# A change to a kernel

A Trainium2 kernel in Tile. Each change is traced through the code before it is run; then its result is given, and at the end why.

## The inputs

From the reference program:

~~~python
D_MODEL = 2048
BATCH = 1
SEQ = 512
DEPTH = 2
HEAD_DIM = 128
RET_HEADS = 6
RET_W = RET_HEADS * HEAD_DIM
RET_CHUNK = 128
DIFF_HEADS = 4
DIFF_QK = HEAD_DIM // 2
DIFF_W = DIFF_HEADS * HEAD_DIM
Q_BLOCK = 128
LRU_W = 768
LRU_BLOCKS = 8
LRU_BW = LRU_W // LRU_BLOCKS
CONV_W = 4
LRU_C = 8.0
D_MIX = RET_W + DIFF_W + LRU_W
SPLIT_SIZES = (RET_W, RET_W, RET_W, RET_W,
               DIFF_W, DIFF_W, DIFF_W, DIFF_W,
               LRU_W, LRU_W)
D_IN = sum(SPLIT_SIZES)
ROPE_THETA = 10000.0
EPS = 1e-6
kernel_name = "hybrid_retention_diffattn_rglru_block"
_drawn_inputs = setup_inputs
def setup_inputs(seed: int = 0) -> dict:
    key = jax.random.key(seed)
    ks = jax.random.split(key, 20)
    f32 = jnp.float32
    x = jax.random.normal(ks[0], (BATCH, SEQ, D_MODEL), f32)
    positions = jnp.broadcast_to(jnp.arange(SEQ, dtype=jnp.int32), (BATCH, SEQ))
    pre_norm_g = 1.0 + 0.05 * jax.random.normal(ks[1], (DEPTH, D_MODEL), f32)
    w_in = jax.random.normal(ks[2], (DEPTH, D_MODEL, D_IN), f32) * (D_MODEL ** -0.5)
    diff_lambda_q1 = 0.1 * jax.random.normal(ks[3], (DEPTH, DIFF_QK), f32)
    diff_lambda_k1 = 0.1 * jax.random.normal(ks[4], (DEPTH, DIFF_QK), f32)
    diff_lambda_q2 = 0.1 * jax.random.normal(ks[5], (DEPTH, DIFF_QK), f32)
    diff_lambda_k2 = 0.1 * jax.random.normal(ks[6], (DEPTH, DIFF_QK), f32)
    diff_subln_g = 1.0 + 0.05 * jax.random.normal(ks[7], (DEPTH, HEAD_DIM), f32)
    lru_conv_w = jax.random.normal(ks[8], (DEPTH, CONV_W, LRU_W), f32) * (CONV_W ** -0.5)
    lru_conv_b = 0.01 * jax.random.normal(ks[9], (DEPTH, LRU_W), f32)
    lru_wa = jax.random.normal(ks[10], (DEPTH, LRU_BLOCKS, LRU_BW, LRU_BW), f32) * (LRU_BW ** -0.5)
    lru_ba = 0.01 * jax.random.normal(ks[11], (DEPTH, LRU_W), f32)
    lru_wx = jax.random.normal(ks[12], (DEPTH, LRU_BLOCKS, LRU_BW, LRU_BW), f32) * (LRU_BW ** -0.5)
    lru_bx = 0.01 * jax.random.normal(ks[13], (DEPTH, LRU_W), f32)
    u = jax.random.uniform(ks[14], (DEPTH, LRU_W), f32, minval=0.9, maxval=0.999)
    s = u ** (1.0 / LRU_C)
    lru_lambda = jnp.log(s) - jnp.log1p(-s)
    w_out = jax.random.normal(ks[15], (DEPTH, D_MIX, D_MODEL), f32) * (D_MIX ** -0.5)
    post_norm_g = 1.0 + 0.05 * jax.random.normal(ks[16], (DEPTH, D_MODEL), f32)
    return {"x": x, "positions": positions, "pre_norm_g": pre_norm_g, "w_in": w_in,
            "diff_lambda_q1": diff_lambda_q1, "diff_lambda_k1": diff_lambda_k1,
            "diff_lambda_q2": diff_lambda_q2, "diff_lambda_k2": diff_lambda_k2,
            "diff_subln_g": diff_subln_g, "lru_conv_w": lru_conv_w, "lru_conv_b": lru_conv_b,
            "lru_wa": lru_wa, "lru_ba": lru_ba, "lru_wx": lru_wx, "lru_bx": lru_bx,
            "lru_lambda": lru_lambda, "w_out": w_out, "post_norm_g": post_norm_g}
def setup_inputs(seed=0):
    import zlib
    import numpy as np
    out = dict(_drawn_inputs(seed))
    spreads = {}
    factors = {'lru_ba': 49.682, 'lru_bx': 29.224}
    for name, (base, spread) in spreads.items():
        noise = np.random.default_rng([zlib.crc32(name.encode()), seed]).standard_normal(out[name].shape)
        drawn = base * np.exp(spread * noise) if base else spread * noise
        out[name] = __import__('jax').numpy.asarray(drawn.astype(out[name].dtype))
    for name, factor in factors.items():
        out[name] = (out[name] * factor).astype(out[name].dtype)
    return out
~~~

## The kernel

This version passes the check below.

~~~python
import math
from collections import deque
from itertools import chain
from contextlib import ExitStack
from fractions import Fraction
import numpy as np
import concourse.bass as bass
import concourse.tile as tile
from concourse import mybir
from concourse._compat import with_exitstack
F32 = mybir.dt.float32
F32R = mybir.dt.float32r
I32 = mybir.dt.int32
BF16 = mybir.dt.bfloat16
AF = mybir.ActivationFunctionType
ALU = mybir.AluOpType
AX = mybir.AxisListType
PSUM = bass.MemoryType.PSUM
DRAM = bass.MemoryType.DRAM
P = 128
DM = 2048
S = 512
DEPTH = 2
NK = DM // P
NT = S // P
D_IN = 6656
D_MIX = 2048
RET_H = 6
DIFF_H = 4
LRU_W = 768
LRU_T = LRU_W // P
BW = 96
EPS = 1e-6
NU = 77
WBUFS = 3
NWARM = 8
XLEAD = {0: 0, 1: 1, 2: 2, 4: 3, 5: 4, 6: 5}
C_RQ, C_RV, C_RG, C_DQ, C_DK, C_DV, C_DG, C_LX = 0, 1536, 2304, 3072, 3584, 4096, 4608, 5120
PP_G, PP_CW, PP_CB, PP_BA, PP_BX, PP_LAM, PP_SUB, PP_SB, PP_N = 0, 16, 40, 46, 52, 58, 64, 65, 69
CP_INV, CP_SGN, CP_KW, CP_KD, CP_G1, CP_G2, CP_N = 0, 1, 2, 8, 14, 20, 26
CM_ID, CM_RET, CM_DIFF, CM_N = 0, 128, 256, 768
_INV_RET = [
    1065353216, 1063071321, 1061099790, 1059396409, 1057924709, 1056341746, 1054144565, 1052246229,
    1050606087, 1049189025, 1047353397, 1045237791, 1043409929, 1041830679, 1040466226, 1038387316,
    1036350251, 1034590252, 1033069632, 1031712886, 1029442674, 1027481237, 1025786578, 1024322413,
    1022704600, 1020518671, 1018630055, 1016998312, 1015588504, 1013719326, 1011614550, 1009796049,
    1008224885, 1006867417, 1004756202, 1002729568, 1000978578, 999465745, 998072996, 995814407,
    993863012, 992177030, 990720361, 989067887, 986893149, 985014201, 983390812, 981988222,
    980085658, 977991660, 976182470, 974619350, 973268833, 971125476, 969109218, 967367195,
    965862107, 964433539, 962186513, 960245111, 958567761, 957118550, 955431585, 953267991,
]
_INV_DIFF = [
    1065353216, 1061157137, 1058010522, 1054337179, 1050798235, 1047712803, 1043732615, 1040747895,
    1036831949, 1033475085, 1030116802, 1026341397, 1023510243, 1019364175, 1016180025, 1012562930,
    1008981770, 1005959600, 1001931932, 998911607, 995049016, 991652109, 988353832, 984533390,
    981668463, 977573004, 974350870, 970790693, 967166816, 964208661, 960132947, 957076594,
]
def _pieces(scale, bits, count):
    rest = Fraction(62831853071795864769252867665590057683943387987502, 10 ** 49) * scale
    unit = Fraction(2) ** int(rest).bit_length()
    out = []
    for _ in range(count):
        unit /= 2 ** bits
        q = rest // unit * unit
        rest -= q
        out.append(float(q))
    return out
class Pass:
    def __init__(self, form, wsrc, kts, banks, act, evac, defer=False):
        self.form, self.wsrc, self.kts = form, wsrc, kts
        self.banks, self.act, self.evac, self.defer = banks, act, evac, defer
@with_exitstack
def tile_hybrid_trunk(ctx, tc, x, xt, pos, ppar, lamqk, w_in, gw, w_out, postg, cp, cm, out):
    nc = tc.nc
    V, A, G, T = nc.vector, nc.scalar, nc.gpsimd, nc.tensor
    ctx.enter_context(tc.manual_schedule(engines={mybir.EngineType.SP}))
    const = ctx.enter_context(tc.tile_pool(name="const", bufs=1))
    up = ctx.enter_context(tc.tile_pool(name="up", bufs=NU))
    wp = ctx.enter_context(tc.tile_pool(name="wp", bufs=WBUFS))
    tp = ctx.enter_context(tc.tile_pool(name="tp", bufs=8))
    pb = ctx.enter_context(tc.tile_pool(name="pb", bufs=4, space=PSUM))
    pm = ctx.enter_context(tc.tile_pool(name="pm", bufs=3, space=PSUM))
    pa = ctx.enter_context(tc.tile_pool(name="pa", bufs=1, space=PSUM))
    dp = ctx.enter_context(tc.tile_pool(name="dp", bufs=1, space=DRAM))
    uid = [0]
    def nm(s):
        uid[0] += 1
        return f"{s}_{uid[0]}"
    def U(s, dt=F32):
        return up.tile([P, S], dt, tag="u", name=nm(s))
    def tiny(s, n):
        t = tp.tile([P, 32], F32, tag="tiny", name=nm(s))
        return t[:, :n]
    def SM(s):
        return pm.tile([P, S], F32, tag="sm", name=nm(s))
    x2 = x.rearrange("b s d -> (b s) d")
    out2 = out.rearrange("b s d -> (b s) d")
    xs = dp.tile([S, DM], F32, name="xs")
    cmt = const.tile([P, CM_N], F32, name="cmt")
    cpt = const.tile([P, CP_N], F32, name="cpt")
    ident = cmt[:, CM_ID:CM_ID + P]
    mret = cmt[:, CM_RET:CM_RET + P]
    pp = []
    for l in range(DEPTH):
        pp.append(const.tile([P, PP_N], F32, name=f"pp{l}"))
    nc.scalar.dma_start(pp[0], ppar[0])
    mhalf = const.tile([P, 8], F32, name="mhalf")
    G.memset(mhalf, -0.5)
    ones = const.tile([P, 1], F32, name="ones")
    G.memset(ones, 1.0)
    A.activation(ones, ones, AF.Identity)
    passes = []
    chunk_list = []
    chunk_tiles = {}
    loaded = [0]
    def load_chunk(i):
        p, c = chunk_list[i]
        raw = wp.tile([P, 2, S], F32, tag="raw", name=nm("raw"))
        hi = wp.tile([P, 2, S], F32R, tag="whi", name=nm("whi"))
        lo = wp.tile([P, 2, S], F32R, tag="wlo", name=nm("wlo"))
        src = p.wsrc[c].rearrange("p (k c) -> p k c", k=2)
        for a, b in (((0, 1), (1, 2)) if i == 0 else ((0, 2),)):
            if i == 0:
                load_xt(a)
            nc.sync.dma_start(raw[:, a:b, :], src[:, a:b, :])
            A.copy(hi[:, a:b, :], raw[:, a:b, :])
            V.tensor_tensor(lo[:, a:b, :], raw[:, a:b, :], hi[:, a:b, :], op=ALU.subtract)
        chunk_tiles[i] = (hi, lo)
    def ensure(i):
        while loaded[0] <= min(i, len(chunk_list) - 1):
            load_chunk(loaded[0])
            loaded[0] += 1
    side = deque()
    def pump(n=1):
        for _ in range(n):
            for g in list(side)[:2]:
                try:
                    next(g)
                except StopIteration:
                    side.remove(g)
    def drain():
        while side:
            pump()
    cbase = [0]
    def run_pass(p):
        nb = len(p.banks)
        ps = {b: pb.tile([P, S], F32, tag="big", name=nm("big")) for b in p.banks}
        nch = len(p.kts) // 2
        base = cbase[0]
        cbase[0] += nch
        cnt = {b: 0 for b in p.banks}
        total = len(p.kts) * 3
        def mm(c, b):
            hi, lo = chunk_tiles[base + c]
            for kk in range(2):
                ah, al = p.act[p.kts[2 * c + kk]]
                for wt, at in ((hi, ah), (hi, al), (lo, ah)):
                    if p.form == "A":
                        lhsT, rhs = wt[:, kk, b * P:(b + 1) * P], at
                    else:
                        lhsT, rhs = at[:, b * P:(b + 1) * P], wt[:, kk, :]
                    T.matmul(ps[b], lhsT=lhsT, rhs=rhs, start=(cnt[b] == 0), stop=(cnt[b] == total - 1))
                    cnt[b] += 1
            if cnt[b] == total:
                p.evac(b, ps[b])
        order = []
        rest = 0
        if p.defer:
            order += [(c, b) for c in range(2) for b in p.banks[:2]]
            order += [(c, b) for b in p.banks[2:] for c in range(2)]
            rest = 2
        tail = nch - (2 if nb == 4 else 3)
        for c in range(rest, tail):
            order += [(c, b) for b in p.banks]
        for b in p.banks:
            order += [(c, b) for c in range(tail, nch)]
        for n, (c, b) in enumerate(order):
            ensure(base + max(c, n // nb) + 2)
            mm(c, b)
            if n % 2 == 1:
                pump()
        for c in range(nch):
            del chunk_tiles[base + c]
    cos_r = const.tile([P, S], F32, name="cos_r")
    sin_r = const.tile([P, S], F32, name="sin_r")
    cos_d = const.tile([P, S], F32, name="cos_d")
    sin_d = const.tile([P, S], F32, name="sin_d")
    magic = 12582912.0
    def tables():
        pi_ = U("posi", I32)
        nc.gpsimd.dma_start(pi_, pos.rearrange("b s -> (b s)").partition_broadcast(P))
        nc.gpsimd.dma_start(cpt, cp)
        nc.gpsimd.dma_start(pp[1], ppar[1])
        r = U("ang")
        V.tensor_copy(r, pi_)
        V.tensor_scalar(r, r, cpt[:, CP_INV:CP_INV + 1], None, op0=ALU.mult)
        yield
        tau = 2.0 * math.pi
        def turns(src, unit):
            k = U("turn")
            V.tensor_scalar(k, src, 1.0 / unit, magic, op0=ALU.mult, op1=ALU.add)
            V.tensor_scalar(k, k, -magic, None, op0=ALU.add)
            return k
        def take(k, piece):
            V.scalar_tensor_tensor(r, k, -piece, r, op0=ALU.mult, op1=ALU.add)
        pA = _pieces(32768, 10, 6)
        pB = _pieces(1, 8, 6)
        pC = _pieces(1, 16, 3)
        k1 = turns(r, tau * 32768)
        take(k1, pA[0])
        take(k1, pA[1])
        yield
        k2 = turns(r, tau)
        take(k2, pB[0])
        take(k2, pB[1])
        take(k1, pA[2])
        yield
        k3 = turns(r, tau)
        take(k3, pC[0])
        take(k2, pB[2])
        take(k1, pA[3])
        yield
        k4 = turns(r, tau)
        take(k4, pC[0])
        take(k4, pC[1])
        take(k3, pC[1])
        yield
        for k, q in ((k2, pB[3]), (k1, pA[4]), (k2, pB[4]), (k1, pA[5]), (k2, pB[5]), (k3, pC[2]), (k4, pC[2])):
            take(k, q)
        lim = 3.1415925
        V.tensor_scalar(r, r, lim, -lim, op0=ALU.min, op1=ALU.max)
        yield
        rc = U("rc")
        V.scalar_tensor_tensor(rc, r, -1.0, r, op0=ALU.mult, op1=ALU.max)
        V.tensor_scalar(rc, rc, -1.0, math.pi / 2, op0=ALU.mult, op1=ALU.add)
        yield
        A.activation(sin_r[0:64, :], r[0:64, :], AF.Sin)
        A.activation(sin_r[64:128, :], r[0:64, :], AF.Sin, scale=-1.0)
        A.activation(cos_r[0:64, :], rc[0:64, :], AF.Sin)
        A.activation(cos_r[64:128, :], rc[0:64, :], AF.Sin)
        yield
        sg = cpt[64:128, CP_SGN:CP_SGN + 1]
        A.activation(sin_d[0:64, :], r[64:128, :], AF.Sin, scale=sg)
        A.activation(sin_d[64:128, :], r[64:128, :], AF.Sin, scale=sg)
        A.activation(cos_d[0:64, :], rc[64:128, :], AF.Sin)
        A.activation(cos_d[64:128, :], rc[64:128, :], AF.Sin)
        yield
    ssx = const.tile([P, NT, 4], F32, name="ssx")
    ssy = const.tile([P, NT, 4], F32, name="ssy")
    rstd = const.tile([P, NT], F32, name="rstd")
    junk = const.tile([P, S], F32, name="junk")
    lamneg = const.tile([P, DEPTH], F32, name="lamneg")
    lruc = const.tile([P, DEPTH, LRU_T], F32, name="lruc")
    subg = const.tile([P, DEPTH], F32, name="subg")
    def rsqrt_mean(dst, src, n, w):
        t = tiny("ms", w)
        V.tensor_scalar(t, src, 1.0 / n, EPS, op0=ALU.mult, op1=ALU.add)
        G.tensor_tensor(dst, t, mhalf[:, :w], op=ALU.pow)
    def layer_params(l):
        lam_init = 0.8 - 0.6 * math.exp(-0.3 * l)
        lq = U("lq")
        nc.gpsimd.dma_start(lq[:, :256], lamqk[l].partition_broadcast(P))
        d = tiny("dots", 2)
        for j in range(2):
            V.tensor_tensor(lq[:, 256 + 64 * j:320 + 64 * j], lq[:, 128 * j:128 * j + 64],
                            lq[:, 128 * j + 64:128 * j + 128], op=ALU.mult)
            V.tensor_reduce(d[:, j:j + 1], lq[:, 256 + 64 * j:320 + 64 * j], op=ALU.add, axis=AX.X)
        yield
        two = tiny("two", 8)
        V.memset(two, 2.0)
        log2e = 1.4426950408889634
        V.tensor_scalar(d, d, log2e, None, op0=ALU.mult)
        e = tiny("e", 2)
        G.tensor_tensor(e, two[:, :2], d, op=ALU.pow)
        yield
        V.tensor_tensor(lamneg[:, l:l + 1], e[:, 1:2], e[:, 0:1], op=ALU.subtract)
        V.tensor_scalar(lamneg[:, l:l + 1], lamneg[:, l:l + 1], -lam_init, None, op0=ALU.add)
        V.tensor_scalar(subg[:, l:l + 1], pp[l][:, PP_SUB:PP_SUB + 1], 1.0 - lam_init, None, op0=ALU.mult)
        lam = pp[l][:, PP_LAM:PP_LAM + LRU_T]
        na = tiny("na", LRU_T)
        V.tensor_scalar(na, lam, -1.0, None, op0=ALU.mult)
        V.tensor_tensor(na, na, lam, op=ALU.min)
        V.tensor_scalar(na, na, log2e, None, op0=ALU.mult)
        u = tiny("u", LRU_T)
        G.tensor_tensor(u, two[:, :LRU_T], na, op=ALU.pow)
        yield
        den = tiny("den", LRU_T)
        V.tensor_scalar(den, u, 2.0, None, op0=ALU.add)
        V.reciprocal(den, den)
        V.tensor_tensor(u, u, den, op=ALU.mult)
        s2 = tiny("s2", LRU_T)
        V.tensor_tensor(s2, u, u, op=ALU.mult)
        acc = tiny("acc", LRU_T)
        V.tensor_scalar(acc, s2, 1.0 / 19, 1.0 / 17, op0=ALU.mult, op1=ALU.add)
        for n in (15, 13, 11, 9, 7, 5, 3, 1):
            V.tensor_tensor(acc, acc, s2, op=ALU.mult)
            V.tensor_scalar(acc, acc, 1.0 / n, None, op0=ALU.add)
        V.tensor_tensor(acc, acc, u, op=ALU.mult)
        mn = tiny("mn", LRU_T)
        V.tensor_scalar(mn, lam, 0.0, None, op0=ALU.min)
        V.scalar_tensor_tensor(acc, acc, -2.0, mn, op0=ALU.mult, op1=ALU.add)
        V.tensor_scalar(lruc[:, l, :], acc, 8.0, None, op0=ALU.mult)
        yield
    def layer_rstd(st):
        ss = tiny("ss", NT)
        V.tensor_reduce(ss, ssx, op=ALU.add, axis=AX.X)
        rsqrt_mean(rstd, ss, DM, NT)
        yield
        ps = SM("rsb")
        for tb in range(NT):
            rb = tp.tile([P, P], F32, tag="rb", name=nm("rb"), bufs=2)
            V.tensor_copy(rb, rstd[:, tb:tb + 1].to_broadcast([P, P]))
            T.transpose(ps[:, tb * P:(tb + 1) * P], rb, ident)
        st["rsb"] = U("rsb")
        V.tensor_copy(st["rsb"], ps)
        yield
    def rope(st, raw, dst, key, kind):
        t2 = U("rt2")
        if kind == "ret":
            V.tensor_tensor(t2[64:128, :], raw[0:64, :], sin_r[0:64, :], op=ALU.mult)
            V.tensor_tensor(t2[0:64, :], raw[64:128, :], sin_r[64:128, :], op=ALU.mult)
            G.tensor_tensor(raw, raw, cos_r, op=ALU.mult)
        else:
            for a, b in ((0, 32), (32, 0), (64, 96), (96, 64)):
                V.tensor_tensor(t2[b:b + 32, :], raw[a:a + 32, :], sin_d[a:a + 32, :], op=ALU.mult)
            G.tensor_tensor(raw, raw, cos_d, op=ALU.mult)
        G.tensor_tensor(raw, raw, t2, op=ALU.add)
        dst[key] = raw
        yield
    def evac_rope(st, ps, dst, key, kind):
        raw = U("qk")
        V.tensor_tensor(raw, ps, st["rsb"], op=ALU.mult)
        side.append(rope(st, raw, dst, key, kind))
    def diff_attention(l, st):
        dq, dk, dv = st["dq"], st["dk"], st["dv"]
        st["dod"] = {}
        units = [(i, h) for i in range(NT) for h in range(DIFF_H)]
        s0s, s1s, wts, accs, pws = {}, {}, {}, {}, {}
        def stage_a(i, h):
            n = (i + 1) * P
            if h == 0:
                s0s[i] = tiny("s0", 4)
                s1s[i] = tiny("s1", 4)
            mx = tiny("mx", 2)
            prob = []
            sc = []
            for c in range(2):
                ps = SM("sc")
                sc.append(ps)
                T.matmul(ps[:, :n], lhsT=dq[h][c * 64:(c + 1) * 64, i * P:(i + 1) * P],
                         rhs=dk[h][c * 64:(c + 1) * 64, :n], start=True, stop=True)
            for c in range(2):
                V.tensor_tensor_reduce(out=sc[c][:, :n], in0=sc[c][:, :n],
                                       in1=cmt[:, CM_DIFF + S - n:CM_DIFF + S], scale=1.0, scalar=-3e38,
                                       op0=ALU.add, op1=ALU.max, accum_out=mx[:, c:c + 1])
            V.tensor_scalar(mx, mx, -0.125, None, op0=ALU.mult)
            for c, sums in ((0, s0s[i]), (1, s1s[i])):
                p = U("pr")
                A.activation(p[:, :n], sc[c][:, :n], AF.Exp, bias=mx[:, c:c + 1], scale=0.125,
                             accum_out=sums[:, h:h + 1])
                prob.append(p)
            cc = tiny("cc", 1)
            V.reciprocal(cc, s1s[i][:, h:h + 1])
            V.scalar_tensor_tensor(cc, cc, lamneg[:, l:l + 1], s0s[i][:, h:h + 1], op0=ALU.mult, op1=ALU.mult)
            V.scalar_tensor_tensor(prob[0][:, :n], prob[1][:, :n], cc, prob[0][:, :n], op0=ALU.mult, op1=ALU.add)
            pws[i, h] = prob[0]
        def stage_b(i, h):
            n = (i + 1) * P
            w = pws.pop((i, h))
            ps = SM("wT")
            for kb in range(i + 1):
                T.transpose(ps[:, kb * P:(kb + 1) * P], w[:, kb * P:(kb + 1) * P], ident)
            wt = U("wT")
            A.copy(wt[:, :n], ps[:, :n])
            wts[i, h] = wt
        def stage_c(i, h):
            if h == 0:
                accs[i] = pa.tile([P, S], F32, tag="acc", name=nm("acc"))
            wt = wts.pop((i, h))
            for kb in range(i + 1):
                T.matmul(accs[i][:, h * P:(h + 1) * P], lhsT=wt[:, kb * P:(kb + 1) * P],
                         rhs=dv[kb][:, h * P:(h + 1) * P], start=(kb == 0), stop=(kb == i))
            if h == DIFF_H - 1:
                o = U("dod")
                V.tensor_copy(o, accs[i])
                sq = U("dsq")
                A.activation(sq, accs[i], AF.Square)
                ss = tiny("dss", 4)
                V.tensor_reduce(ss, sq.rearrange("p (h e) -> p h e", h=DIFF_H), op=ALU.add, axis=AX.X)
                r0 = tiny("r0", 4)
                V.reciprocal(r0, s0s[i])
                V.tensor_tensor(ss, ss, r0, op=ALU.mult)
                V.tensor_tensor(ss, ss, r0, op=ALU.mult)
                f = tiny("df", 4)
                rsqrt_mean(f, ss, P, 4)
                V.tensor_tensor(f, f, r0, op=ALU.mult)
                o3 = o.rearrange("p (h e) -> p h e", h=DIFF_H)
                V.tensor_tensor(o3, o3, f[:, :, None].to_broadcast([P, DIFF_H, P]), op=ALU.mult)
                st["dod"][i] = o
        for n in range(len(units) + 2):
            if n < len(units):
                stage_a(*units[n])
            if 0 <= n - 1 < len(units):
                stage_b(*units[n - 1])
            if 0 <= n - 2 < len(units):
                stage_c(*units[n - 2])
            yield
            if units[min(n, 15)][0] >= 2:
                yield
    def evac_dv(st):
        def f(tb, ps):
            t = U("dv")
            A.activation(t, ps, AF.Identity, scale=rstd[:, tb:tb + 1])
            st["dv"][tb] = t
        return f
    def silu_gate(ps, tb, width, name):
        s = U(name)
        A.activation(s[:, :width], ps, AF.Sigmoid, scale=rstd[:, tb:tb + 1])
        return s
    def evac_dg(st):
        def f(tb, ps):
            s = silu_gate(ps, tb, S, "dgs")
            V.scalar_tensor_tensor(s, ps, rstd[:, tb:tb + 1], s, op0=ALU.mult, op1=ALU.mult)
            st["dg"][tb] = s
        return f
    def diff_final(l, st):
        for tb in range(NT):
            V.tensor_tensor(st["dod"][tb], st["dod"][tb], st["dg"][tb], op=ALU.mult)
        yield
        for h in range(DIFF_H):
            ps = SM("dT")
            for tb in range(NT):
                T.transpose(ps[:, tb * P:(tb + 1) * P], st["dod"][tb][:, h * P:(h + 1) * P], ident)
            hi, lo = U("mhi", F32R), U("mlo", F32R)
            A.activation(hi, ps, AF.Identity, scale=subg[:, l:l + 1])
            V.scalar_tensor_tensor(lo, ps, subg[:, l:l + 1], hi, op0=ALU.mult, op1=ALU.subtract)
            st["mix"][6 + h] = (hi, lo)
            yield
    def lru_half(l, st, hf):
        pr = pp[l]
        wts = []
        for g in range(2):
            raw, hi, lo = U("gwr"), U("gwh", F32R), U("gwl", F32R)
            nw = 4 * BW
            nc.gpsimd.dma_start(raw[:BW, :nw], gw[l, hf, g])
            A.copy(hi[:BW, :nw], raw[:BW, :nw])
            V.tensor_tensor(lo[:BW, :nw], raw[:BW, :nw], hi[:BW, :nw], op=ALU.subtract)
            wts.append((hi, lo))
        yield
        xc, xh, xl = [], [], []
        x4h, x4l = U("x4h", F32R), U("x4l", F32R)
        for j in range(3):
            t = 3 * hf + j
            lx = st["lx"][t]
            cw = [pr[:, PP_CW + 4 * t + q:PP_CW + 4 * t + q + 1] for q in range(4)]
            c = U("xc")
            V.tensor_scalar(c, lx, cw[3], pr[:, PP_CB + t:PP_CB + t + 1], op0=ALU.mult, op1=ALU.add)
            for q in (2, 1, 0):
                d = 3 - q
                V.scalar_tensor_tensor(c[:, d:], lx[:, :S - d], cw[q], c[:, d:], op0=ALU.mult, op1=ALU.add)
            h = U("xh", F32R)
            A.copy(h, c)
            A.copy(x4h[32 * j:32 * j + 32, :], c[BW:P, :])
            lo = U("xl", F32R)
            V.tensor_tensor(lo[:BW, :], c[:BW, :], h[:BW, :], op=ALU.subtract)
            V.tensor_tensor(x4l[32 * j:32 * j + 32, :], c[BW:P, :], h[BW:P, :], op=ALU.subtract)
            xc.append(c), xh.append(h), xl.append(lo)
            yield
        xh.append(x4h), xl.append(x4l)
        gates = [[U("gt") for _ in range(3)] for _ in range(2)]
        for g in range(2):
            wh, wl = wts[g]
            for b in range(4):
                ps = SM("gate")
                cols = slice(b * BW, (b + 1) * BW)
                for n, (wt, at) in enumerate(((wh, xh[b]), (wh, xl[b]), (wl, xh[b]))):
                    T.matmul(ps[:BW, :], lhsT=wt[:BW, cols], rhs=at[:BW, :], start=(n == 0), stop=(n == 2))
                if b < 3:
                    bcol = (PP_BA, PP_BX)[g] + 3 * hf + b
                    A.activation(gates[g][b][:BW, :], ps[:BW, :], AF.Sigmoid, bias=pr[:BW, bcol:bcol + 1])
                else:
                    bcol = PP_SB + 2 * g + hf
                    for j in range(3):
                        A.activation(gates[g][j][BW:P, :], ps[32 * j:32 * j + 32, :], AF.Sigmoid,
                                     bias=pr[32 * j:32 * j + 32, bcol:bcol + 1])
                yield
        for j in range(3):
            G.tensor_tensor(gates[1][j], gates[1][j], xc[j], op=ALU.mult)
        nms, as_ = [], []
        for j in range(3):
            t = 3 * hf + j
            c = lruc[:, l, t:t + 1]
            a = U("la")
            A.activation(a, gates[0][j], AF.Exp, scale=c)
            th = U("lt")
            A.activation(th, gates[0][j], AF.Tanh, scale=c)
            a2 = gates[0][j]
            G.tensor_tensor(a2, a, a, op=ALU.mult)
            V.scalar_tensor_tensor(a2, a2, 1.0, th, op0=ALU.add, op1=ALU.mult)
            nms.append(a2), as_.append(a)
            yield
        for j in range(3):
            t = 3 * hf + j
            A.activation(nms[j], nms[j], AF.Sqrt, scale=-1.0)
            V.tensor_tensor(nms[j], nms[j], gates[1][j], op=ALU.mult)
            h = U("lh")
            V.tensor_tensor_scan(h, as_[j], nms[j], 0.0, op0=ALU.mult, op1=ALU.add)
            st["lh"][t] = h
            yield
    def evac_lx(st, ps, t):
        o = U("lx")
        V.tensor_tensor(o, ps, st["rsb"], op=ALU.mult)
        st["lx"][t] = o
    def evac_lg(st, ps, t):
        o = U("lg")
        V.tensor_tensor(o, ps, st["rsb"], op=ALU.mult)
        s = U("lgs")
        A.activation(s, o, AF.Sigmoid)
        G.tensor_tensor(s, s, o, op=ALU.mult)
        st["lg"][t] = s
    def lru_final(st):
        for t in range(LRU_T):
            m = st["lh"][t]
            V.tensor_tensor(m, m, st["lg"][t], op=ALU.mult)
            hi, lo = U("mhi", F32R), U("mlo", F32R)
            A.copy(hi, m)
            V.tensor_tensor(lo, m, hi, op=ALU.subtract)
            st["mix"][10 + t] = (hi, lo)
            yield
    def ret_head(l, st, h):
        q, k, v = st["rq"][h], st["rk"][h], st["rv"][h]
        ps = SM("rs")
        for n in range(NT):
            T.matmul(ps[:, n * P:(n + 1) * P], lhsT=k[:, n * P:(n + 1) * P], rhs=q[:, n * P:(n + 1) * P],
                     start=True, stop=True)
        pk = SM("rk")
        for n in range(NT - 1):
            T.transpose(pk[:, n * P:(n + 1) * P], k[:, n * P:(n + 1) * P], ident)
        sT = U("sT")
        V.scalar_tensor_tensor(sT.rearrange("p (n i) -> p n i", n=NT), ps.rearrange("p (n i) -> p n i", n=NT),
                               cpt[:, CP_KW + h:CP_KW + h + 1], mret[:, None, :].to_broadcast([P, NT, P]),
                               op0=ALU.mult, op1=ALU.mult)
        kn = U("kn")
        A.activation(kn[:, :384], pk[:, :384], AF.Identity, scale=cpt[:, CP_KD + h:CP_KD + h + 1])
        yield
        pv = SM("kv")
        for n in range(NT - 1):
            T.matmul(pv[:, n * P:(n + 1) * P], lhsT=kn[:, n * P:(n + 1) * P], rhs=v[:, n * P:(n + 1) * P],
                     start=True, stop=True)
        dec = math.exp(P * math.log1p(-(2.0 ** (-5 - h))))
        sst = U("rst")
        V.tensor_copy(sst[:, :P], pv[:, :P])
        for n in (1, 2):
            V.scalar_tensor_tensor(sst[:, n * P:(n + 1) * P], sst[:, (n - 1) * P:n * P], dec,
                                   pv[:, n * P:(n + 1) * P], op0=ALU.mult, op1=ALU.add)
        yield
        po = SM("ro")
        for n in range(NT):
            T.matmul(po[:, n * P:(n + 1) * P], lhsT=sT[:, n * P:(n + 1) * P], rhs=v[:, n * P:(n + 1) * P],
                     start=True, stop=(n == 0))
            if n:
                T.matmul(po[:, n * P:(n + 1) * P], lhsT=q[:, n * P:(n + 1) * P],
                         rhs=sst[:, (n - 1) * P:n * P], start=False, stop=True)
        sq = U("rsq")
        A.activation(sq, po, AF.Square)
        ss = tiny("rss", 4)
        V.tensor_reduce(ss, sq.rearrange("p (n e) -> p n e", n=NT), op=ALU.add, axis=AX.X)
        V.tensor_scalar(ss, ss, cpt[:, CP_G2 + h:CP_G2 + h + 1], EPS, op0=ALU.mult, op1=ALU.add)
        f = tiny("rf", 4)
        G.tensor_tensor(f, ss, mhalf[:, :4], op=ALU.pow)
        V.tensor_scalar(f, f, cpt[:, CP_G1 + h:CP_G1 + h + 1], None, op0=ALU.mult)
        o = U("ro")
        V.tensor_tensor(o.rearrange("p (n e) -> p n e", n=NT), po.rearrange("p (n e) -> p n e", n=NT),
                        f[:, :, None].to_broadcast([P, NT, P]), op=ALU.mult)
        st["ro"][h] = o
        del st["rq"][h], st["rk"][h], st["rv"][h]
        yield
    def ret_all(l, st, heads):
        for h in heads:
            yield from ret_head(l, st, h)
    def ret_final(st, heads):
        for h in heads:
            o = st["ro"].pop(h)
            G.tensor_tensor(o, o, st["rg"][h], op=ALU.mult)
            ps = SM("rT")
            for tb in range(NT):
                T.transpose(ps[:, tb * P:(tb + 1) * P], o[:, tb * P:(tb + 1) * P], ident)
            hi, lo = U("mhi", F32R), U("mlo", F32R)
            A.copy(hi, ps)
            V.tensor_tensor(lo, ps, hi, op=ALU.subtract)
            st["mix"][h] = (hi, lo)
            yield
    def evac_rvg(st, items):
        def f(tb, ps):
            gl = [j for j, (kind, h) in enumerate(items) if kind == "g"]
            if gl:
                g0, g1 = gl[0] * P, (gl[-1] + 1) * P
                s = silu_gate(ps[:, g0:g1], tb, g1 - g0, "rgs")
            for j, (kind, h) in enumerate(items):
                d = st["rv" if kind == "v" else "rg"]
                if h not in d:
                    d[h] = U("r" + kind)
                dst = d[h][:, tb * P:(tb + 1) * P]
                src = ps[:, j * P:(j + 1) * P]
                if kind == "v":
                    if j % 2:
                        A.activation(dst, src, AF.Identity, scale=rstd[:, tb:tb + 1])
                    else:
                        V.tensor_scalar(dst, src, rstd[:, tb:tb + 1], None, op0=ALU.mult)
                else:
                    V.scalar_tensor_tensor(dst, src, rstd[:, tb:tb + 1], s[:, j * P - g0:(j + 1) * P - g0],
                                           op0=ALU.mult, op1=ALU.mult)
        return f
    def load_x(l, st):
        src = x2 if l == 0 else xs
        for tb in range(NT):
            for n in range(4):
                t = U("xr")
                nc.sync.dma_start(t, src[tb * P:(tb + 1) * P, n * S:(n + 1) * S])
                st["xr"][tb, n] = t
                if n % 2:
                    yield
    def evac_y(l, st, n):
        def f(tb, ps):
            y = U("y")
            A.activation(junk, ps, AF.Square, accum_out=ssy[:, tb, n:n + 1])
            st["y"][tb, n] = y
            if n == 3:
                ss = tiny("sy", 1)
                V.tensor_reduce(ss, ssy[:, tb, :], op=ALU.add, axis=AX.X)
                st["ry"][tb] = tiny("ry", 1)
                rsqrt_mean(st["ry"][tb], ss, DM, 1)
            V.tensor_tensor(y, ps, st["pg"][n], op=ALU.mult)
            if n == 3 and l == DEPTH - 1:
                for q in range(4):
                    finish(l, st, tb, q)
            elif n == 3:
                if tb % 2:
                    for q in range(4):
                        for t in (tb - 1, tb):
                            finish(l, st, t, q)
                    if l < DEPTH - 1:
                        for q in range(4):
                            for t in (tb - 1, tb):
                                A.activation(junk, st["y"][t, q], AF.Square, accum_out=ssx[:, t, q:q + 1])
        return f
    def finish(l, st, tb, n):
        last = l == DEPTH - 1
        rs, y, xr = st["ry"][tb], st["y"][tb, n], st["xr"].pop((tb, n))
        if last and n == 3:
            A.activation(y, y, AF.Identity, scale=rs)
            G.tensor_tensor(y, y, xr, op=ALU.add)
        else:
            V.scalar_tensor_tensor(y, y, rs, xr, op0=ALU.mult, op1=ALU.add)
        dst = out2 if last else xs
        eng = nc.sync if last and tb >= 2 else nc.gpsimd
        eng.dma_start(dst[tb * P:(tb + 1) * P, n * S:(n + 1) * S], y)
        if not last:
            hn = st["next"]["h"]
            ps = SM("hT")
            for j in range(4):
                T.transpose(ps[:, j * P:(j + 1) * P], y[:, j * P:(j + 1) * P], ident)
            for j in range(4):
                k = 4 * n + j
                if k not in hn:
                    hn[k] = (U("hhi", F32R), U("hlo", F32R))
                hi, lo = (t[:, tb * P:(tb + 1) * P] for t in hn[k])
                g = pp[l + 1][:, PP_G + k:PP_G + k + 1]
                A.activation(hi, ps[:, j * P:(j + 1) * P], AF.Identity, scale=g)
                V.scalar_tensor_tensor(lo, ps[:, j * P:(j + 1) * P], g, hi, op0=ALU.mult, op1=ALU.subtract)
    def new_state():
        return {k: {} for k in ("h", "dq", "dk", "dv", "dg", "lx", "lg", "lh", "rq", "rk", "rv", "rg", "ro",
                                "mix", "y", "ry", "xr", "pg")}
    states = [new_state() for _ in range(DEPTH)]
    for l in range(DEPTH - 1):
        states[l]["next"] = states[l + 1]
    allk = list(range(NK))
    outk = list(range(10, 16)) + list(range(0, 10))
    layer_passes = []
    for l in range(DEPTH):
        st = states[l]
        W = w_in[l]
        tbs = list(range(NT))
        def A_(c0, evac):
            return Pass("A", W[c0 // S], allk, tbs, st["h"], evac)
        def B_(c0, evac, defer=False):
            return Pass("B", W[c0 // S], allk, tbs, st["h"], evac, defer)
        def ev_rq(st, base):
            def f(b, ps):
                i = base + b
                evac_rope(st, ps, st["rq"] if i < 6 else st["rk"], i % 6, "ret")
            return f
        def ev_l(st, base):
            def f(b, ps):
                i = base + b
                if i < 6:
                    evac_lx(st, ps, i)
                else:
                    evac_lg(st, ps, i - 6)
            return f
        seq = [
            (B_(C_DV, evac_dv(st), l > 0), []),
            (A_(C_DQ, lambda b, ps, st=st: evac_rope(st, ps, st["dq"], b, "diff")), []),
            (A_(C_DK, lambda b, ps, st=st: evac_rope(st, ps, st["dk"], b, "diff")),
             [lambda st=st, l=l: diff_attention(l, st)]),
            (A_(C_LX, ev_l(st, 0)), [lambda st=st, l=l: lru_half(l, st, 0)]),
            (A_(C_LX + 512, ev_l(st, 4)), [lambda st=st, l=l: lru_half(l, st, 1)]),
            (A_(C_LX + 1024, ev_l(st, 8)), [lambda st=st: lru_final(st)]),
            (A_(C_RQ, ev_rq(st, 0)), []),
            (A_(C_RQ + 512, ev_rq(st, 4)), []),
            (A_(C_RQ + 1024, ev_rq(st, 8)), []),
            (B_(C_RV, evac_rvg(st, [("v", 0), ("v", 1), ("v", 2), ("v", 3)])),
             [lambda st=st, l=l: ret_all(l, st, range(4))]),
            (B_(C_RV + 512, evac_rvg(st, [("v", 4), ("v", 5), ("g", 0), ("g", 1)])),
             [lambda st=st, l=l: ret_all(l, st, (4, 5))]),
            (B_(C_RV + 1024, evac_rvg(st, [("g", 2), ("g", 3), ("g", 4), ("g", 5)])),
             [lambda st=st: ret_final(st, range(6))]),
            (B_(C_DG, evac_dg(st)), [lambda st=st, l=l: diff_final(l, st)]),
        ]
        WO = w_out[l]
        for n in range(4):
            groups = [tbs] if n < 3 else [[0, 1], [2, 3]]
            for g in groups:
                seq.append((Pass("B", WO[n], outk, g, st["mix"], evac_y(l, st, n)), []))
        layer_passes.append(seq)
        for p, _ in seq:
            passes.append(p)
            for c in range(len(p.kts) // 2):
                chunk_list.append((p, c))
    st = states[0]
    xts = {}
    def load_xt(k):
        xts[k] = U("xT")
        nc.sync.dma_start(xts[k], xt[k * P:(k + 1) * P, :])
    def start_h(k):
        hi, lo = U("hhi", F32R), U("hlo", F32R)
        g = pp[0][:, PP_G + k:PP_G + k + 1]
        A.activation(hi, xts[k], AF.Identity, scale=g)
        V.scalar_tensor_tensor(lo, xts[k], g, hi, op0=ALU.mult, op1=ALU.subtract)
        st["h"][k] = (hi, lo)
    def start_norm():
        nc.gpsimd.dma_start(cmt, cm)
        acc = U("xsq")
        for k in range(NK):
            sq = acc if k == 0 else U("xs2")
            A.activation(sq, xts[k], AF.Square)
            if k:
                V.tensor_tensor(acc, acc, sq, op=ALU.add)
            if k % 2:
                yield
        yield
        ps = SM("ssx")
        for tb in range(NT):
            T.matmul(ps[:, tb:tb + 1], lhsT=acc[:, tb * P:(tb + 1) * P], rhs=ones, start=True, stop=True)
        V.tensor_copy(ssx[:, :, 0], ps[:, :NT])
        V.memset(ssx[:, :, 1:], 0.0)
        yield from layer_rstd(st)
    warm = const.tile([P, S], BF16, name="warm")
    G.memset(warm, 0.0)
    wps = SM("warm")
    for n in range(NWARM):
        T.matmul(wps, lhsT=warm[:, :P], rhs=warm, start=(n == 0), stop=(n == NWARM - 1))
    V.tensor_copy(junk[:, :1], wps[:, :1])
    for k in range(NK):
        if k % 2 == 0 and k // 2 in XLEAD:
            ensure(XLEAD[k // 2])
        if k > 1:
            load_xt(k)
        start_h(k)
    for l in range(DEPTH):
        st = states[l]
        if l == 0:
            side.append(chain(start_norm(), tables(), layer_params(0), layer_params(1)))
        else:
            side.append(layer_rstd(st))
        for i, (p, tasks) in enumerate(layer_passes[l]):
            if i == 13:
                drain()
            if i in (13, 14, 15, 16):
                n = i - 13
                st["pg"][n] = U("pg")
                nc.gpsimd.dma_start(st["pg"][n], postg[l, n * S:(n + 1) * S].partition_broadcast(P))
            if i == 15:
                side.append(load_x(l, st))
            run_pass(p)
            for t in tasks:
                side.append(t())
def _constants():
    f32 = np.float32
    idx = np.arange(P, dtype=np.float64)
    lg = np.log1p(-np.power(2.0, -5.0 - np.arange(RET_H)))
    cp = np.zeros((P, CP_N), f32)
    cp[:64, CP_INV] = np.array(_INV_RET, np.uint32).view(f32)
    cp[64:96, CP_INV] = np.array(_INV_DIFF, np.uint32).view(f32)
    cp[96:128, CP_INV] = np.array(_INV_DIFF, np.uint32).view(f32)
    cp[:, CP_SGN] = np.where(np.arange(P) >= 96, -1.0, 1.0)
    sc = P ** -0.5
    cp[:, CP_KW:CP_KW + 6] = np.exp(-(idx[:, None] + 1.0) * lg[None, :]) * sc
    cp[:, CP_KD:CP_KD + 6] = np.exp((P - 1.0 - idx[:, None]) * lg[None, :]) * sc
    cp[:, CP_G1:CP_G1 + 6] = np.exp((idx[:, None] + 1.0) * lg[None, :])
    cp[:, CP_G2:CP_G2 + 6] = np.exp(2.0 * (idx[:, None] + 1.0) * lg[None, :]) / P
    cm = np.zeros((P, CM_N), f32)
    cm[:, CM_ID:CM_ID + P] = np.eye(P)
    i = np.arange(P)
    cm[:, CM_RET:CM_RET + P] = (i[None, :] >= i[:, None])
    cm[:, CM_DIFF + 384:CM_DIFF + 512] = np.where(i[None, :] <= i[:, None], 0.0, -1e30)
    return cp, cm
def _lru_order():
    order = []
    for hf in range(2):
        for j in range(3):
            order += range((4 * hf + j) * BW, (4 * hf + j + 1) * BW)
            order += range((4 * hf + 3) * BW + 32 * j, (4 * hf + 3) * BW + 32 * j + 32)
    return np.array(order)
def _param_block(inp, lru):
    f32 = np.float32
    pp = np.zeros((DEPTH, P, PP_N), f32)
    pp[:, :, PP_G:PP_G + NK] = np.asarray(inp["pre_norm_g"]).reshape(DEPTH, NK, P).transpose(0, 2, 1)
    cw = np.asarray(inp["lru_conv_w"])[:, :, lru].reshape(DEPTH, 4, LRU_T, P)
    pp[:, :, PP_CW:PP_CW + 24] = cw.transpose(0, 3, 2, 1).reshape(DEPTH, P, 24)
    for col, name in ((PP_CB, "lru_conv_b"), (PP_BA, "lru_ba"), (PP_BX, "lru_bx"), (PP_LAM, "lru_lambda")):
        v = np.asarray(inp[name])[:, lru]
        pp[:, :, col:col + LRU_T] = v.reshape(DEPTH, LRU_T, P).transpose(0, 2, 1)
    pp[:, :, PP_SUB] = np.asarray(inp["diff_subln_g"])
    for g, name in enumerate(("lru_ba", "lru_bx")):
        for hf in range(2):
            pp[:, :BW, PP_SB + 2 * g + hf] = np.asarray(inp[name])[:, (4 * hf + 3) * BW:(4 * hf + 4) * BW]
    return pp
def _gate_blocks(inp):
    w = np.stack([np.asarray(inp["lru_wa"]), np.asarray(inp["lru_wx"])], axis=1)
    w = w.reshape(DEPTH, 2, 2, 4, BW, BW)
    return w.transpose(0, 2, 1, 4, 3, 5).reshape(DEPTH, 2, 2, BW, 4 * BW)
def _chunks(w):
    d, r, c = w.shape
    w = w.reshape(d, r // (2 * P), 2, P, c // S, S)
    return w.transpose(0, 4, 1, 3, 2, 5).reshape(d, c // S, r // (2 * P), P, 2 * S)
def kernel(**inputs):
    import concourse.bacc as _bacc
    from concourse.bass_utils import run_bass_kernel_spmd as _run
    cp, cm = _constants()
    lru = _lru_order()
    x = np.asarray(inputs["x"])
    w_in, w_out = np.asarray(inputs["w_in"]), np.asarray(inputs["w_out"])
    cols = np.concatenate([np.arange(C_LX), C_LX + lru, C_LX + LRU_W + lru])
    rows = np.concatenate([D_MIX - LRU_W + lru, np.arange(D_MIX - LRU_W)])
    lam = np.concatenate([np.asarray(inputs[f"diff_lambda_{n}"]) for n in ("q1", "k1", "q2", "k2")], axis=1)
    arrays = {
        "in_x": x,
        "in_xt": x[0].T,
        "in_pos": np.asarray(inputs["positions"]),
        "in_ppar": _param_block(inputs, lru),
        "in_lamqk": lam,
        "in_w_in": _chunks(w_in[:, :, cols]),
        "in_gw": _gate_blocks(inputs),
        "in_w_out": _chunks(w_out[:, rows, :]),
        "in_postg": np.asarray(inputs["post_norm_g"]),
        "in_cp": cp,
        "in_cm": cm,
    }
    arrays = {k: np.ascontiguousarray(v) for k, v in arrays.items()}
    nc = _bacc.Bacc("TRN2", target_bir_lowering=False, num_devices=1)
    args = [nc.dram_tensor(k, v.shape, mybir.dt.from_np(v.dtype), kind="ExternalInput").ap()
            for k, v in arrays.items()]
    args.append(nc.dram_tensor("out_0", (1, S, DM), F32, kind="ExternalOutput").ap())
    with tile.TileContext(nc) as tc:
        tile_hybrid_trunk(tc, *args)
    r = _run(nc, [arrays], core_ids=[0])
    return r.results[0]["out_0"]
~~~

## The check

Each version is built for the chip and then run in the instruction-level simulator with its race detector on. The run must end, and the outputs must be finite and agree with the reference within bounds. A version can fail by a data race, a semaphore race, a deadlock, NaN or inf, wrong values, a read of memory that it has not written, or a refusal by the build. The simulator fills memory that was never written with NaN and refuses most reads of bytes that still belong to an earlier tile. Tile gives a tile its slot at its first write; tiles of one tag take their slots in the order in which the code first writes them, while other ready work may be reordered; a deadlock over slots is found when the kernel is built. The race detector takes semaphore waits and drains, with what follows from them, as order. Queue order serves between TensorE's matmuls and transposes, except in the row-tile case below; on another engine it does not order a compute instruction's write after an earlier compute instruction's read, whatever the distance. It also counts as data races, when nothing orders them, two engines on one PSUM bank and 32-partition quadrant, reads included; two matmuls from different row tiles of one tiling mode into one bank and quadrant; and two Pool instructions in which different Q7 cores both read or both write the same 16 partitions, the cores being counted from each operand's start partition. A wait on an engine's compute instruction covers its earlier compute instructions. Most reads of SBUF or PSUM bytes last written under another tensor's name are refused, padding included.

## Change 1, to the kernel above

~~~diff
--- before.py
+++ after.py
@@ -73,7 +73,7 @@
 def tile_hybrid_trunk(ctx, tc, x, xt, pos, ppar, lamqk, w_in, gw, w_out, postg, cp, cm, out):
     nc = tc.nc
     V, A, G, T = nc.vector, nc.scalar, nc.gpsimd, nc.tensor
-    ctx.enter_context(tc.manual_schedule(engines={mybir.EngineType.SP}))
+    ctx.enter_context(tc.manual_schedule(engines={mybir.EngineType.SP,mybir.EngineType.DVE,mybir.EngineType.Activation,mybir.EngineType.Pool,mybir.EngineType.PE}))
     const = ctx.enter_context(tc.tile_pool(name="const", bufs=1))
     up = ctx.enter_context(tc.tile_pool(name="up", bufs=NU))
     wp = ctx.enter_context(tc.tile_pool(name="wp", bufs=WBUFS))
~~~

### Trace

1. There is one hunk. `manual_schedule(engines={SP})` becomes a set that also holds DVE, Activation, Pool and PE. No tile, tag, shape, index or operand changes. What changes is who orders the four compute queues. Before, ready work could move past blocked work there; after, each queue keeps the order in which the code emits it, as SP's did. The builder's code for this is not printed; the name and its existing use are taken in that sense.

2. Question: does a writer waiting for a slot now stand in front of work that its slot's readers need? The pools where live ranges cross emission order are the ones to test.
 - `pb`, 4 slots: each pass evacuates every bank before the next pass writes one. Closed by `if cnt[b] == total: p.evac(b, ps[b])`.
 - `pa`, 1 slot: `accs[i]` is read at `h == DIFF_H - 1`, before the next `i` is first written in `stage_c`. Closed.
 - `wp`, 3 slots per tag: needs a hand run.

3. A pass with nb = 4 has nch = 8 and tail = 6. For n = 0..23, c = n // 4, and `ensure(base + c + 2)` loads chunk c+2 over chunk c-1, whose matmuls were all emitted earlier. That part is sound. The tail order is (6,0),(7,0),(6,1),(7,1),(6,2),(7,2),(6,3),(7,3) for n = 24..31.
 - n = 24: ensure base+8, over base+5, finished.
 - n = 25: c = 7, so ensure base+9. Its `whi` and `wlo` slots are those of base+6, still to be read by (6,1), (6,2), (6,3) at n = 26, 28, 30.
 So `A.copy(hi...)` for base+9 heads the Activation queue, and the `lo` subtraction heads DVE, both until the PE finishes (6,3). The `raw` tile is free, since its readers were emitted at load.

4. Does the PE reach (6,3) without anything ACT or DVE emits after that point? Pass 0 (base 0): pumps come at odd n. `start_norm` takes 8 yields for squares, one more, then the ones matmuls at pump 10 and the `rsb` transposes at pump 11, n = 21. From n = 23 the side work is `tables()`, without PE instructions. The evacuation of bank 0 waits behind the copy, but (6,1)..(7,3) need only their own banks. The PE completes (6,3) and the copy starts. Pass 0 closes.

5. Passes 1 and 2 (DQ, DK): side work is tables, `layer_params` and `rope`, none of it on PE. The tail drains the same way. The suspicion closes there too.

6. Pass 3 (LX, base = 24): `diff_attention` was appended after pass 2. The last rope generator only ends at n = 1, and the attention's iteration 0 runs in the same pump, because `list(side)[:2]` takes both. Iterations 0..7 take pumps 1..8. From iteration 8 `units[...][0] >= 2` adds a second yield: iteration 8 at pump 9, 9 at 11, 10 at 13 (n = 25), 11 at 15 (n = 29).
 - n = 25: chunk 33's `hi` copy and `lo` subtraction are emitted and wait for chunk 30's last reader, (6,3) at n = 30. Then iteration 10 emits two score matmuls, `V.tensor_tensor_reduce`, two `A.activation(... AF.Exp)`, transposes and `A.copy(wt...)`. The DVE and ACT ones stand behind the blocked chunk instructions. Its PE work uses inputs from iteration 9 and can run.
 - n = 29: iteration 11 emits `T.matmul(ps[:, :n]...)` into a new `sm` tile. Three `sm` slots are held by iteration 10's two score tiles and its `wT` tile. Their last readers are the Exp activations and the `wt` copy, all behind the blocked ACT copy.
 - n = 30: (6,3) is emitted on PE after that matmul.

7. The cycle: ACT copy of chunk 33 `hi` waits for PE (6,3); PE (6,3) is behind iteration 11's score matmul; that waits for an `sm` slot; the slot needs ACT instructions queued behind the copy. Could a pump offset save it? An attention iteration at n = 27 or n = 29 that follows one emitted behind the n = 25 load gives the same block, and the count above places one at n = 25 and the next at n = 29. In the earlier version ACT and DVE could run the attention work first, with only the slot order kept within each tag.

8. Other places: pass 4 onward has `lru_half` gate matmuls through `sm` with ACT readers, exposed to the same tail. Races are not raised by stricter order, since dependencies are still tracked; values, operands and space are untouched.

9. Weighing: the loop in step 7 is fixed by emission order, not timing, and involves only slots and queue order. No competing fault appears. The forecast is a slot deadlock, met when the kernel is built. What remains uncertain is only whether the manual mode really pins the emission order for compute engines.

Verdict before the run: it deadlocks (chance of passing: 6 in 100).

### Result

The version deadlocked.

~~~text
DeadlockException: Deadlock detected!
Tile whi_336_1712 (needed by I-1715, InstTensorCopy from kernel.py::126) is waiting for a slot of tag 'whi' of pool 'wp' (bufs=3); all of that tag's slots are held by whi_303_1575, whi_316_1630, whi_333_1700.
Tile raw_410_1998 (needed by I-2001, InstDMACopy from kernel.py::125) is waiting for a slot of tag 'raw' of pool 'wp' (bufs=3); all of that tag's slots are held by raw_335_1711, raw_363_1822, raw_387_1904.
Tile sc_351_1780 (needed by I-1781, InstMatmult from kernel.py::350) is waiting for a slot of tag 'sm' of pool 'pm' (bufs=3); all of that tag's slots are held by sc_340_1726, sc_341_1728, wT_345_1741.
If the tiles on a line above must be live at the same time, raise bufs= for their tag or give some of them another tag.
  line 865, in kernel: with tile.TileContext(nc) as tc:
~~~

## Trying a fix

Steps 3, 6 and 7 found it. `whi_336` is chunk 33, waiting for chunk 30's `whi_303`; `sc_351` is iteration 11's score tile, waiting for `sc_340`, `sc_341` and `wT_345`. `raw_410` is SP stalled behind it. Early loads must wait for emitted readers; early `finish` calls share the slip.

~~~diff
--- before.py
+++ after.py
@@ -175,7 +175,10 @@
         for b in p.banks:
             order += [(c, b) for c in range(tail, nch)]
+        left = [nb] * nch
         for n, (c, b) in enumerate(order):
-            ensure(base + max(c, n // nb) + 2)
+            low = next(k for k in range(nch) if left[k])
+            ensure(base + low + WBUFS - 1)
             mm(c, b)
+            left[c] -= 1
             if n % 2 == 1:
                 pump()
@@ -636,11 +639,11 @@
                     finish(l, st, tb, q)
             elif n == 3:
-                if tb % 2:
+                if tb == NT - 1:
                     for q in range(4):
-                        for t in (tb - 1, tb):
+                        for t in range(NT):
                             finish(l, st, t, q)
                     if l < DEPTH - 1:
                         for q in range(4):
-                            for t in (tb - 1, tb):
+                            for t in range(NT):
                                 A.activation(junk, st["y"][t, q], AF.Square, accum_out=ssx[:, t, q:q + 1])
         return f
~~~

Each in-pass load now follows its old slot's readers, in defer and two-bank passes too. Finishing blocks 0 and 1 before the last output pass would need 32 `mix`, 32 new `h`, 14 `y`, eight remaining `xr` and one `pg`: 87 of 77 `u` slots. Finishing all four after it needs about 65. `tiny` stays within its eight slots in attention and here. A miscounted live range is the main risk; values stay unchanged. Chance of passing: 83 in 100.

The patched version passed the check.

The run confirms that the patched version, not run on a chip, builds and passes with all five engines still manual. The patch cures the fault. It gives up part of the tail prefetch (in a four-bank pass base+8 is still loaded at n = 24, but base+9 moves from n = 25 to n = 31) and the early `finish` of blocks 0 and 1; no run tested either hunk alone, so the second is not proven necessary. "Early loads must wait for emitted readers" is too strong: `XLEAD` still loads chunks 3 to 5 before theirs, and the patched version passes with those loads.

## Why change 1 failed

Under `manual_schedule` an instruction that waits for a slot holds back everything emitted after it on its queue, so none of that work may be needed for PE to reach the slot's last reader. That the added engines keep emission order is not printed, but the message's waits fit it. Before the change only SP was manual, and attention's ready ACT and DVE work could pass the blocked chunk copy.

On a chip. The build stops while the instructions are being ordered, so no program exists and nothing reaches a chip.

The trace in hindsight. Steps 6 and 7 decided it, with the right cause.

Step 3 is false for pass 0: "whose matmuls were all emitted earlier". `XLEAD` loads chunks 3, 4 and 5 in the prologue, before any matmul of the pass. Those loads still close, because chunks 0 to 2 need only `h` tiles 0 to 5, emitted before chunk 3's copy at k = 8. Step 3 is also false for the first pass of layer 1, which sets `defer`: there n = 2 is (1,0), so `ensure` loads base+3 over base+0 before (0,2) and (0,3) are emitted at n = 4 and n = 6. The trace did not examine that load; in the patched version it waits until both are emitted.

Step 8 is false about the `lru_half` gate matmuls. After one pump for the weights and three for the convolutions, the eight gate steps take pumps 5 to 12 of the pass that follows, n = 9 to 23. They and their ACT readers are emitted before the load at n = 25. Step 9's "No competing fault appears" overlooks the `defer` load and the early `finish` calls, for which the fix counts 87 of 77 `u` slots; no run tested either, since the build stopped in pass 3. Step 9's doubt, whether manual mode pins the compute engines, rested on a guess about the builder; the message bears out that it does.

To carry over. When compute engines are put under `manual_schedule`, follow each instruction that is emitted before the last reader of the slot it needs, and check whether later work on its queue must run, or free a slot, before the engine of that reader can reach it.
